# A change to a kernel

A Trainium2 kernel in Tile. Each change is traced through the code before it is run; then its result is given, and at the end why.

## The inputs

From the reference program:

~~~python
D_MODEL = 4096
BATCH = 1
SEQ = 256
DEPTH = 1
MIX_WIDTH = D_MODEL
CONV_WIDTH_CH = MIX_WIDTH // 2
ATTN_HEADS = 16
HEAD_DIM = 128
ATTN_WIDTH = ATTN_HEADS * HEAD_DIM
CONV_KERNEL = 31
DILATED_PATTERNS = ((128, 1), (512, 4), (2048, 16))
ATTN_BLOCK = 128
REL_BUCKETS = 32
REL_MAX_DISTANCE = 1024
NORM_EPS = 1e-6
LN_EPS = 1e-5
NEG_INF = -1e30
IN_SPLITS = (CONV_WIDTH_CH, CONV_WIDTH_CH, CONV_WIDTH_CH,
             ATTN_WIDTH, ATTN_WIDTH, ATTN_WIDTH, ATTN_WIDTH)
IN_WIDTH = sum(IN_SPLITS)
kernel_name = "hybrid_conformer_conv_dilated_window_attn_encoder"
_drawn_inputs = setup_inputs
def setup_inputs(seed: int = 0) -> dict:
    key = jax.random.key(seed)
    ks = jax.random.split(key, 12)
    f32 = jnp.float32
    x = jax.random.normal(ks[0], (BATCH, SEQ, D_MODEL), f32)
    norm_g = 1.0 + 0.02 * jax.random.normal(ks[1], (DEPTH, D_MODEL), f32)
    w_in = jax.random.normal(ks[2], (DEPTH, D_MODEL, IN_WIDTH), f32) * D_MODEL ** -0.5
    q_norm_g = 1.0 + 0.02 * jax.random.normal(ks[3], (DEPTH, HEAD_DIM), f32)
    k_norm_g = 1.0 + 0.02 * jax.random.normal(ks[4], (DEPTH, HEAD_DIM), f32)
    rel_bias = 0.5 * jax.random.normal(ks[5], (REL_BUCKETS, ATTN_HEADS), f32)
    conv_w = jax.random.normal(ks[6], (DEPTH, CONV_KERNEL, CONV_WIDTH_CH), f32) * CONV_KERNEL ** -0.5
    conv_b = 0.02 * jax.random.normal(ks[7], (DEPTH, CONV_WIDTH_CH), f32)
    conv_ln_g = 1.0 + 0.02 * jax.random.normal(ks[8], (DEPTH, CONV_WIDTH_CH), f32)
    conv_ln_b = 0.02 * jax.random.normal(ks[9], (DEPTH, CONV_WIDTH_CH), f32)
    w_out = jax.random.normal(ks[10], (DEPTH, MIX_WIDTH, D_MODEL), f32) * MIX_WIDTH ** -0.5
    return {"x": x, "norm_g": norm_g, "w_in": w_in, "q_norm_g": q_norm_g, "k_norm_g": k_norm_g,
            "rel_bias": rel_bias, "conv_w": conv_w, "conv_b": conv_b, "conv_ln_g": conv_ln_g,
            "conv_ln_b": conv_ln_b, "w_out": w_out}
def setup_inputs(seed=0):
    import zlib
    import numpy as np
    out = dict(_drawn_inputs(seed))
    spreads = {}
    factors = {'norm_g': 7.086,
     'q_norm_g': 8.0,
     'k_norm_g': 8.0,
     'conv_b': 5.978,
     'conv_ln_g': 8.0,
     'conv_ln_b': 8.0}
    for name, (base, spread) in spreads.items():
        noise = np.random.default_rng([zlib.crc32(name.encode()), seed]).standard_normal(out[name].shape)
        drawn = base * np.exp(spread * noise) if base else spread * noise
        out[name] = __import__('jax').numpy.asarray(drawn.astype(out[name].dtype))
    for name, factor in factors.items():
        out[name] = (out[name] * factor).astype(out[name].dtype)
    return out
~~~

## The kernel

This version passes the check below.

~~~python
import math
from collections import deque
from contextlib import ExitStack
import numpy as np
import concourse.bass as bass
import concourse.tile as tile
from concourse import mybir
from concourse.masks import make_identity
from concourse._compat import with_exitstack
F32 = mybir.dt.float32
F32R = mybir.dt.float32r
AF = mybir.ActivationFunctionType
ALU = mybir.AluOpType
AX = mybir.AxisListType
P = 128
S = 256
D = 4096
KT = D // P
NH = 16
DH = 128
CW = 2048
TAPS = 31
MID = TAPS // 2
NORM_EPS = 1e-6
LN_EPS = 1e-5
SCALE = DH ** -0.5
NEG = -1e30
RB = 32
NDEL = 2 * S
DVE_STEP, ACT_STEP = 950, 1400
AHEAD = 3
SQUARES = {(c, 2 + s): [(c, s)] for c in range(1, 7) for s in range(2)}
SQUARES |= {(1, s): [(0, s)] for s in range(2)} | {(7, s): [(7, s)] for s in range(2)}
EVAC_TABLE = {"conv": AF.Sigmoid, "agv": AF.Silu, "gate": AF.Silu}
C_VAL, C_GLU, C_GATE, C_Q, C_K, C_V, C_AG = (2048 * i for i in range(7))
def _bias_index():
    out = np.zeros((RB + 1, NDEL), np.float32)
    half, exact, dmax = RB // 2, RB // 4, 1024
    for m in range(NDEL):
        d = m - (S - 1)
        n = abs(d)
        if n < exact:
            b = n
        else:
            b = exact + int(
                np.float32(np.log(np.float32(n) / np.float32(exact)))
                / np.float32(math.log(dmax / exact))
                * np.float32(half - exact)
            )
            b = min(b, half - 1)
        b += half if d > 0 else 0
        out[b, m] = 1.0
        c = int(n <= 64) + int(n % 4 == 0 and n <= 256) + int(n % 16 == 0 and n <= 1024)
        out[RB, m] = math.log(c) if c else NEG
    return out
class Lane:
    def __init__(self, width):
        self.gens = deque()
        self.width = width
    def add(self, gen):
        self.gens.append(gen)
    def step(self, left):
        spent = 0
        for gen in list(self.gens)[: self.width]:
            if min(left) <= 0:
                break
            try:
                cost = next(gen) or 0
            except StopIteration:
                self.gens.remove(gen)
                continue
            cost = cost if isinstance(cost, tuple) else (cost, 0)
            for i in range(2):
                left[i] -= cost[i]
            spent += sum(cost)
        return spent
@with_exitstack
def layer_kernel(
    ctx: ExitStack,
    tc: tile.TileContext,
    x,
    norm_g,
    w_in,
    q_norm_g,
    k_norm_g,
    rel_bias,
    conv_w,
    conv_b,
    conv_ln_g,
    conv_ln_b,
    w_out,
    bias_index,
    out,
):
    nc = tc.nc
    xs = x[0].rearrange("(s p) d -> p s d", p=P)
    w_in, w_out = w_in[0], w_out[0]
    const = ctx.enter_context(tc.tile_pool(name="const", bufs=1))
    sb = ctx.enter_context(tc.tile_pool(name="sb", bufs=1))
    ps = ctx.enter_context(tc.tile_pool(name="ps", bufs=1, space=bass.MemoryType.PSUM))
    def t4(name):
        return sb.tile([P, 4, 256], F32, tag="c4", bufs=15, name=name)
    def t2(name):
        return sb.tile([P, 512], F32, tag="t2", bufs=6, name=name)
    def h2(name):
        return t2(name).rearrange("p (a b) -> p a b", a=2)
    def side(name):
        return ps.tile([P, 512], F32, tag="side", bufs=4, name=name)
    ident = const.tile([P, P], F32, name="ident")
    make_identity(nc, ident)
    ones = const.tile([P, P], F32, name="ones")
    nc.vector.memset(ones, 1.0 / CW)
    def transpose(dst, src):
        n = src.shape[0]
        nc.tensor.transpose(dst, src, ident[:n, :n])
    def rsqrt(src, shape, mul, eps, name):
        n = int(np.prod(shape[1:]))
        tag = "rs_small" if n <= 32 else "rs_big"
        v = sb.tile(shape, F32, tag=tag, bufs=6, name=name + "v")
        r = sb.tile(shape, F32, tag=tag, bufs=6, name=name + "r")
        t = sb.tile(shape, F32, tag=tag, bufs=6, name=name + "t")
        cost = 60 + n
        nc.vector.tensor_scalar(v, src, mul, eps, op0=ALU.mult, op1=ALU.add)
        yield cost
        nc.scalar.activation(r, v, AF.Sqrt)
        yield
        nc.vector.reciprocal(r, r)
        nc.vector.tensor_mul(t, r, r)
        yield 3 * cost
        nc.vector.tensor_mul(t, t, v)
        nc.vector.tensor_scalar(t, t, -0.5, 1.5, op0=ALU.mult, op1=ALU.add)
        nc.vector.tensor_mul(r, r, t)
        yield 3 * cost
        return r
    warm = const.tile([P, 1], F32, name="warm")
    nc.scalar.copy(warm, ones[:, 0:1])
    g_rows = const.tile([KT, P], F32, name="g_rows")
    nc.scalar.dma_start(g_rows, norm_g[0].rearrange("(r p) -> r p", p=P))
    g_cols = const.tile([P, KT], F32, name="g_cols")
    vec_cols = const.tile([P, P], F32, name="vec_cols")
    layout = {}
    def col(nm, i=0):
        return vec_cols[:, layout[nm] + i : layout[nm] + i + 1]
    n_pairs = KT // 2
    groups = []
    for cb in range(4):
        groups.append(("conv", cb, w_in, C_GLU + 512 * cb, C_VAL + 512 * cb))
    for hg in range(4):
        groups.append(("agv", hg, w_in, C_AG + 512 * hg, C_V + 512 * hg))
        groups.append(("qk", hg, w_in, C_Q + 512 * hg, C_K + 512 * hg))
    for gp in range(2):
        groups.append(("gate", gp, w_in, C_GATE + 1024 * gp, C_GATE + 1024 * gp + 512))
    n_in = len(groups)
    for og in range(4):
        groups.append(("out", og, w_out, 1024 * og, 1024 * og + 512))
    NG = len(groups)
    raw_tiles = {}
    def load_pair(j, pieces=1):
        g, jj = divmod(j, n_pairs)
        if g >= NG:
            return
        kind, idx, w, c0, c1 = groups[g]
        if kind == "out":
            jj = (jj + n_pairs // 2) % n_pairs
        rt = sb.tile([P, 2, 2, 512], F32, tag="raw", bufs=3, name=f"raw{j}")
        raw_tiles[j] = rt
        step = 2 // pieces
        for k in range(0, 2, step):
            for e, c in enumerate((c0, c1)):
                r = 256 * jj + P * k
                nc.sync.dma_start(
                    rt[:, k : k + step, e, :],
                    w[r : r + P * step, c : c + 512].rearrange("(k p) e -> p k e", p=P),
                )
            yield
    w_split = {}
    def split_w(n):
        if n >= NG * KT:
            return
        j, kk = divmod(n, 2)
        src = raw_tiles[j][:, kk].rearrange("p e c -> p (e c)")
        wh = sb.tile([P, 1024], F32R, tag="wh", bufs=AHEAD + 1, name=f"wh{n}")
        wl = sb.tile([P, 1024], F32R, tag="wl", bufs=AHEAD + 1, name=f"wl{n}")
        nc.scalar.copy(wh, src)
        nc.vector.tensor_sub(wl, src, wh.bitcast(F32))
        w_split[n] = (wh, wl)
        if kk == 1:
            del raw_tiles[j]
            list(load_pair(j + 3))
    xh, xl = {}, {}
    def new_split(k, nm):
        h = sb.tile([P, S], F32R, tag="xh", bufs=KT, name=f"{nm}h{k}")
        l = sb.tile([P, S], F32R, tag="xl", bufs=KT, name=f"{nm}l{k}")
        return h, l
    ss = const.tile([P, 2, 8], F32, name="ss")
    x_chunks = {}
    def load_x(c, lo=0, hi=512):
        if lo == 0:
            t = t4(f"x{c}").rearrange("p a b -> p (a b)")
            x_chunks[c] = t.rearrange("p (s d) -> p s d", s=2)
        nc.sync.dma_start(x_chunks[c][:, :, lo:hi], xs[:, :, 512 * c + lo : 512 * c + hi])
    def split_x(k):
        c, kk = divmod(k, 4)
        xc = x_chunks[c]
        pt = side(f"xT{k}")
        for s in range(2):
            transpose(pt[:, P * s : P * s + P], xc[:, s, P * kk : P * kk + P])
        h, l = new_split(k, "x")
        nc.scalar.activation(h, pt[:, :S], AF.Copy, scale=g_cols[:, k : k + 1])
        nc.vector.scalar_tensor_tensor(
            l, pt[:, :S], g_cols[:, k : k + 1], h.bitcast(F32), op0=ALU.mult, op1=ALU.subtract
        )
        xh[k], xl[k] = h, l
        if (c, kk) in SQUARES:
            for c2, s in SQUARES[(c, kk)]:
                junk = t2(f"junk{c2}_{s}")
                nc.scalar.activation(
                    junk, x_chunks[c2][:, s, :], AF.Square, accum_out=ss[:, s, c2 : c2 + 1]
                )
        if kk == 3 and c + 3 < 8:
            load_x(c + 3)
    state = {}
    def finish_rstd():
        tot = const.tile([P, 2], F32, name="sstot")
        nc.vector.reduce_sum(tot, ss, axis=AX.X)
        r = yield from rsqrt(tot, [P, 2], 1.0 / D, NORM_EPS, "rx")
        keep = const.tile([P, 2], F32, name="rstd")
        nc.vector.tensor_copy(keep, r)
        state["rstd"] = [keep[:, s : s + 1] for s in range(2)]
    gqk = const.tile([P, 1], F32, name="gqk")
    wT = const.tile([P, 16, 32], F32, name="wT")
    bias_dram = tc.dram_tile([NH, NDEL], F32, name="bias_dram")
    def setup_gen():
        for _ in range(8):
            yield
        rows = const.tile([P, P], F32, name="rows")
        nc.gpsimd.memset(rows, 0.0)
        r0 = 0
        for nm, src in (
            ("conv_b", conv_b),
            ("ln_g", conv_ln_g),
            ("ln_b", conv_ln_b),
            ("q_g", q_norm_g),
            ("k_g", k_norm_g),
        ):
            n = src.shape[1] // P
            nc.gpsimd.dma_start(rows[r0 : r0 + n, :], src[0].rearrange("(r p) -> r p", p=P))
            layout[nm] = r0
            r0 += n
        cwa = t4("cwa").rearrange("p a b -> p (a b)")
        cwb = t4("cwb").rearrange("p a b -> p (a b)")
        for hh, t in enumerate((cwa, cwb)):
            nc.gpsimd.memset(t, 0.0)
            nc.gpsimd.dma_start(t[0:TAPS, :], conv_w[0][:, 1024 * hh : 1024 * hh + 1024])
        for _ in range(4):
            yield
        pv = side("pvec")
        transpose(pv[:, :P], rows)
        yield
        nc.vector.tensor_copy(vec_cols, pv[:, :P])
        nc.vector.tensor_mul(gqk, col("q_g"), col("k_g"))
        yield
        pw = side("pw")
        for t in range(16):
            src = (cwa if t < 8 else cwb)[0:32, P * (t % 8) : P * (t % 8) + P]
            transpose(pw[:, 32 * t : 32 * t + 32], src)
            if t % 8 == 7:
                yield
        nc.scalar.copy(wT.rearrange("p a b -> p (a b)"), pw)
        yield
        rb = const.tile([RB + 1, NH], F32, name="rb")
        nc.gpsimd.memset(rb, 1.0)
        nc.gpsimd.dma_start(rb[0:RB, :], rel_bias)
        oh = t2("oh")
        nc.gpsimd.dma_start(oh[0 : RB + 1, :], bias_index)
        for _ in range(4):
            yield
        pb = side("pb")
        nc.tensor.matmul(pb[0:NH, :], rb, oh[0 : RB + 1, :], start=True, stop=True)
        yield
        tb = t2("tb")
        nc.scalar.copy(tb[0:NH, :], pb[0:NH, :])
        nc.gpsimd.dma_start(bias_dram, tb[0:NH, :])
        yield
    aT, cT, mixA = {}, {}, {}
    conv_ready = {}
    def backwards(ap):
        *lead, (step, n) = ap.ap
        return bass.AP(
            tensor=ap.tensor, offset=ap.offset + (n - 1) * step, ap=[*lead, [-step, n]]
        )
    def turn(tile_, name, flip=False):
        tmp = t4(name)
        src = tile_.rearrange("p a b -> p (a b)")
        flat = tmp.rearrange("p a b -> p (a b)")
        for s in range(2):
            nc.vector.transpose(flat[:, 512 * s : 512 * s + 512], src[:, 512 * s : 512 * s + 512])
            yield 620
        blocks = flat.rearrange("p (s t b x) -> p s t b x", s=2, t=4, b=4)
        dst = src.rearrange("p (t s a x) -> p s t a x", t=4, s=2, a=4)
        for b in range(4):
            for a in range(4):
                v = blocks[32 * a : 32 * a + 32, :, :, b, :]
                to = 3 - a if flip else a
                nc.scalar.copy(
                    dst[32 * b : 32 * b + 32, :, :, to, :], backwards(v) if flip else v
                )
                if a % 2 == 1:
                    yield 0, 620
    def glu_post(cb, a):
        yield
        yield from turn(a, f"turn_a{cb}")
        aT[cb] = a
        conv_ready[cb] = True
    def conv_gen(cb):
        while cb not in conv_ready:
            yield
        a = aT[cb]
        c = cT[cb] = t4(f"cT{cb}")
        for tp in range(0, 4, 2):
            for t in (tp, tp + 1):
                ch = 4 * cb + t
                nc.vector.tensor_scalar(
                    c[:, t, :], a[:, t, :], wT[:, ch, MID : MID + 1], col("conv_b", ch),
                    op0=ALU.mult, op1=ALU.add,
                )
                yield 335
            for k in range(TAPS):
                sh = k - MID
                if sh == 0:
                    continue
                lo, hi = max(0, -sh), min(S, S - sh)
                for t in (tp, tp + 1):
                    ch = 4 * cb + t
                    nc.vector.scalar_tensor_tensor(
                        c[:, t, lo:hi], a[:, t, lo + sh : hi + sh], wT[:, ch, k : k + 1],
                        c[:, t, lo:hi], op0=ALU.mult, op1=ALU.add,
                    )
                    yield 335
    def bcast4(ap):
        return bass.AP(tensor=ap.tensor, offset=ap.offset, ap=[ap.ap[0], [0, 4], [1, S]])
    def channel_mean(srcs, name):
        tot = sb.tile([P, S], F32, tag="rs_big", bufs=6, name=name + "tot")
        for i, make in enumerate(srcs):
            v = make()
            if i:
                part = sb.tile([P, S], F32, tag="rs_big", bufs=6, name=f"{name}p{i}")
            else:
                part = tot
            nc.vector.reduce_sum(part, v.rearrange("p t s -> p s t"), axis=AX.X)
            yield 1135
            if i:
                nc.vector.tensor_add(tot, tot, part)
                yield 335
        yield
        yield
        pm = side(name + "pm")
        nc.tensor.matmul(pm[:, :S], ones, tot, start=True, stop=True)
        yield
        return pm
    conv_done = {}
    def ln_gen():
        pm = yield from channel_mean([lambda cb=cb: cT[cb] for cb in range(4)], "mu")
        mu = sb.tile([P, S], F32, tag="rs_big", bufs=6, name="mu")
        nc.scalar.copy(mu, pm[:, :S])
        yield
        for cb in range(4):
            nc.vector.tensor_sub(cT[cb], cT[cb], bcast4(mu))
            yield 1135
        def square(cb):
            sq = t4(f"sq{cb}")
            nc.scalar.activation(sq, cT[cb], AF.Square)
            return sq
        pv = yield from channel_mean([lambda cb=cb: square(cb) for cb in range(4)], "va")
        r = yield from rsqrt(pv[:, :S], [P, S], 1.0, LN_EPS, "rc")
        for cb in range(4):
            nc.vector.tensor_mul(cT[cb], cT[cb], bcast4(r))
            yield 1135
        for cb in range(4):
            for t in range(4):
                ch = 4 * cb + t
                nc.scalar.activation(
                    cT[cb][:, t, :], cT[cb][:, t, :], AF.Silu,
                    bias=col("ln_b", ch), scale=col("ln_g", ch),
                )
                if t % 2 == 1:
                    yield 900
            conv_done[cb] = True
    mix_ready = {}
    def gate_post(cb, g):
        yield
        yield from turn(g, f"turn_g{cb}")
        while cb not in conv_done:
            yield
        for t in range(4):
            nc.vector.tensor_mul(cT[cb][:, t, :], cT[cb][:, t, :], g[:, t, :])
            mix_ready[NH + 4 * cb + t] = cT[cb][:, t, :]
            yield 335
    def ag_post(hg, ag):
        yield
        yield from turn(ag, f"turn_ag{hg}")
        mixA[hg] = ag
    vt, qt, kt = {}, {}, {}
    qk_ready = {}
    def qk_norm(hg):
        st = sb.tile([P, 16], F32, tag="rs_small", bufs=6, name=f"ssqk{hg}")
        both = (qt[hg], kt[hg])
        for i, src in enumerate(both):
            sq = t4(f"sq{hg}_{i}")
            nc.scalar.activation(sq, src, AF.Square)
            yield 0, 1000
            yield
            for s in range(2):
                o = 8 * i + 4 * s
                v = sq.rearrange("p a b -> p (a b)")[:, 512 * s : 512 * s + 512]
                nc.vector.reduce_sum(
                    st[:, o : o + 4], v.rearrange("p (h d) -> p h d", h=4), axis=AX.X
                )
                yield 600
        r = yield from rsqrt(st, [P, 16], 1.0 / DH, NORM_EPS, f"rqk{hg}")
        for i, src in enumerate(both):
            for s in range(2):
                v = src.rearrange("p a b -> p (a b)")[:, 512 * s : 512 * s + 512]
                v = v.rearrange("p (h d) -> p h d", h=4)
                a = r[:, 8 * i + 4 * s : 8 * i + 4 * s + 4]
                rb = bass.AP(tensor=a.tensor, offset=a.offset, ap=[a.ap[0], [1, 4], [0, DH]])
                nc.vector.tensor_mul(v, v, rb)
                yield 600
        yield from turn(qt[hg], f"turn_q{hg}", flip=True)
        yield from turn(kt[hg], f"turn_k{hg}")
        yield
        nc.vector.tensor_scalar_mul(kt[hg], kt[hg], gqk)
        yield 650
        qk_ready[hg] = True
    def head_gen(hg, hh):
        h = 4 * hg + hh
        hs = slice(DH * hh, DH * hh + DH)
        while hg not in qk_ready:
            yield
        T = sb.tile([P, 384], F32, tag="toep", bufs=2, name=f"T{h}")
        nc.gpsimd.dma_start(
            T,
            bass.AP(
                tensor=bias_dram.tensor,
                offset=bias_dram.offset + h * NDEL,
                ap=[[1, P], [1, 384]],
            ),
        )
        psc = side(f"psc{h}").rearrange("p (i j) -> p i j", i=2)
        for it in range(2):
            nc.tensor.matmul(
                psc[:, it, :], qt[hg][:, hh, P * it : P * it + P], kt[hg][:, hh, :],
                start=True, stop=True,
            )
        yield
        pr = t2(f"pr{h}")
        pi = pr.rearrange("p (i j) -> p i j", i=2)
        window = bass.AP(tensor=T.tensor, offset=T.offset + P, ap=[T.ap[0], [-P, 2], [1, 256]])
        nc.vector.scalar_tensor_tensor(pi, psc, SCALE, window, op0=ALU.mult, op1=ALU.add)
        nm = sb.tile([P, 2], F32, tag="st", bufs=8, name=f"nm{h}")
        z = sb.tile([P, 2], F32, tag="st", bufs=8, name=f"z{h}")
        nc.vector.reduce_max(nm, pi, axis=AX.X, negate=True)
        yield 1200
        for it in range(2):
            nc.scalar.activation(
                pi[:, it, :], pi[:, it, :], AF.Exp,
                bias=nm[:, it : it + 1], accum_out=z[:, it : it + 1],
            )
        yield 0, 700
        nc.vector.reciprocal(z, z)
        for it in range(2):
            nc.vector.tensor_scalar_mul(pi[:, it, :], pi[:, it, :], z[:, it : it + 1])
        yield 600
        tmp = t2(f"turn_p{h}")
        nc.vector.transpose(tmp, pr)
        yield 620
        blocks = tmp.rearrange("p (i j b x) -> p j i b x", i=2, j=2, b=4)
        dst = pr.rearrange("p (j i a x) -> p j i a x", j=2, i=2, a=4)
        for b in range(4):
            for a in range(4):
                nc.scalar.copy(
                    dst[32 * b : 32 * b + 32, :, :, 3 - a, :],
                    backwards(blocks[32 * a : 32 * a + 32, :, :, b, :]),
                )
            yield 0, 800
        yield
        pT = pr.rearrange("p (j i) -> p j i", j=2)
        po = side(f"po{h}")
        for jt in range(2):
            nc.tensor.matmul(
                po[:, :S], vt[hg][:, jt, hs], pT[:, jt, :], start=jt == 0, stop=jt == 1
            )
        yield
        m = mixA[hg][:, hh, :]
        nc.vector.tensor_mul(m, m, po[:, :S])
        mix_ready[h] = m
        yield 400
    mh, ml = {}, {}
    progress = {"in": -1}
    def mix_split_gen():
        for kk in range(KT):
            while not (kk in mix_ready and progress["in"] >= kk + 2):
                yield
            h, l = new_split(kk, "m")
            src = mix_ready[kk]
            nc.scalar.copy(h, src)
            nc.vector.tensor_sub(l, src, h.bitcast(F32))
            mh[kk], ml[kk] = h, l
            yield 335
    fg, mix_lane, conv_lane = Lane(3), Lane(1), Lane(1)
    fg.add(setup_gen())
    for cb in range(4):
        conv_lane.add(conv_gen(cb))
    conv_lane.add(ln_gen())
    mix_lane.add(mix_split_gen())
    left = [0, 0]
    def pump():
        for i, quota in enumerate((DVE_STEP, ACT_STEP)):
            left[i] = min(left[i] + quota, quota)
        mix_lane.step(left)
        fg.step(left)
        for _ in range(8):
            if not conv_lane.step(left):
                break
    xr_tiles = {}
    def evacuate(g, e, accs):
        kind, idx = groups[g][:2]
        rstd = state.get("rstd")
        if kind == "out":
            for s in range(2):
                t = xr_tiles[(g, e)][:, s, :]
                nc.vector.tensor_add(t, t, accs[s])
                c = groups[g][3 + e]
                eng = nc.sync if g == NG - 1 else nc.gpsimd
                eng.dma_start(out[0][P * s : P * s + P, c : c + 512], t)
            return
        if kind == "conv" and e == 1:
            pair = state["sig"]
        else:
            tile_ = t4(f"{kind}{idx}_{e}")
            pair = tile_.rearrange("p a b -> p (a b)").rearrange("p (s c) -> p s c", s=2)
        for s in range(2):
            t = pair[:, s, :]
            if kind == "conv" and e == 0:
                nc.scalar.activation(t, accs[s], AF.Sigmoid, scale=rstd[s])
                state["sig"], state["sig_tile"] = pair, tile_
            elif kind == "conv":
                nc.vector.scalar_tensor_tensor(t, accs[s], rstd[s], t, op0=ALU.mult, op1=ALU.mult)
            elif kind == "gate" or (kind == "agv" and e == 0):
                nc.scalar.activation(t, accs[s], AF.Silu, scale=rstd[s])
            elif s == 0:
                nc.vector.tensor_scalar_mul(t, accs[s], rstd[s])
            else:
                nc.scalar.activation(t, accs[s], AF.Copy, scale=rstd[s])
        if kind == "conv" and e == 1:
            fg.add(glu_post(idx, state["sig_tile"]))
        elif kind == "gate":
            fg.add(gate_post(2 * idx + e, tile_))
        elif kind == "agv" and e == 0:
            fg.add(ag_post(idx, tile_))
        elif kind == "agv":
            vt[idx] = pair
        elif kind == "qk" and e == 0:
            qt[idx] = tile_
        elif kind == "qk":
            kt[idx] = tile_
            fg.add(qk_norm(idx))
            for hh in range(4):
                fg.add(head_gen(idx, hh))
    accs = {}
    def products(n, e, part):
        g, k = divmod(n, KT)
        if k == 0 and part == 0:
            accs[(g, e)] = [
                ps.tile([P, 512], F32, tag="acc", bufs=4, name=f"acc{g}_{e}_{s}") for s in range(2)
            ]
        if g < n_in:
            h, l = xh[k], xl[k]
        else:
            while k not in mh:
                pump()
            h, l = mh[k], ml[k]
        w = w_split[n][part][:, 512 * e : 512 * e + 512]
        for s in range(2):
            a = accs[(g, e)][s]
            hs, ls = h[:, P * s : P * s + P], l[:, P * s : P * s + P]
            if part == 0:
                nc.tensor.matmul(a, hs, w, start=k == 0, stop=False)
                nc.tensor.matmul(a, ls, w, start=False, stop=False)
            else:
                nc.tensor.matmul(a, hs, w, start=False, stop=k == KT - 1)
        if part == 1:
            if k == KT - 1:
                evacuate(g, e, accs.pop((g, e)))
            if e == 1:
                del w_split[n]
    load_x(0, 0, P)
    first = load_pair(0, pieces=2)
    next(first)
    load_x(0, P, 2 * P)
    list(first)
    load_x(0, 2 * P, 512)
    second = load_pair(1, pieces=2)
    next(second)
    load_x(1, 0, P)
    list(second)
    load_x(1, P, 512)
    list(load_pair(2))
    load_x(2)
    spin = side("spin")
    def spin_up(n):
        for _ in range(n):
            nc.tensor.matmul(spin[:, :P], ones, ones, start=True, stop=True)
    spin_up(5)
    pg = side("pg")
    transpose(pg[:, :KT], g_rows)
    nc.vector.tensor_copy(g_cols, pg[:, :KT])
    split_x(0)
    split_w(0)
    spin_up(4)
    split_x(1)
    for n in range(NG * KT):
        g, k = divmod(n, KT)
        if g == n_in - 1:
            progress["in"] = k
        elif g >= n_in:
            progress["in"] = KT + 2
        if groups[g][0] == "out" and k in (8, 12):
            e = (k - 8) // 4
            c = groups[g][3 + e]
            t = t4(f"xr{g}_{e}").rearrange("p a b -> p (a b)").rearrange("p (s c) -> p s c", s=2)
            nc.gpsimd.dma_start(t, xs[:, :, c : c + 512])
            xr_tiles[(g, e)] = t
        products(n, 0, 0)
        if n == 0:
            split_w(1)
            products(n, 0, 1)
            split_x(2)
            split_w(2)
            split_x(3)
            split_w(3)
            rstd_steps = finish_rstd()
        else:
            if k == KT - 1:
                products(n, 0, 1)
            if k > 0:
                products(n - 1, 1, 0)
                products(n - 1, 1, 1)
            if n + 3 < KT and n > 1:
                split_x(n + 3)
            split_w(n + AHEAD)
            if k < KT - 1:
                products(n, 0, 1)
            else:
                products(n, 1, 0)
                products(n, 1, 1)
            if n == 1:
                split_x(n + 3)
        if k == KT - 3 and groups[g][0] in EVAC_TABLE:
            nc.scalar.activation(warm, ones[:, 0:1], EVAC_TABLE[groups[g][0]])
        if 26 <= n <= 28:
            next(rstd_steps)
        elif n == 29:
            list(rstd_steps)
        pump()
_BIAS_INDEX = _bias_index()
_INS = [
    "x", "norm_g", "w_in", "q_norm_g", "k_norm_g", "rel_bias", "conv_w", "conv_b",
    "conv_ln_g", "conv_ln_b", "w_out",
]
_OUT = ((1, S, D), "float32")
def kernel(**inputs):
    import concourse.bacc as _bacc
    from concourse.bass_utils import run_bass_kernel_spmd as _run
    nc = _bacc.Bacc("TRN2", target_bir_lowering=False, num_devices=1)
    arrays, args = {}, []
    feed = {name: inputs[name] for name in _INS}
    feed["bias_index"] = _BIAS_INDEX
    for name, a in feed.items():
        a = np.ascontiguousarray(a)
        arrays[f"in_{name}_dram"] = a
        args.append(
            nc.dram_tensor(
                f"in_{name}_dram", a.shape, mybir.dt.from_np(a.dtype), kind="ExternalInput"
            ).ap()
        )
    args.append(
        nc.dram_tensor(
            "out_dram", _OUT[0], mybir.dt.from_np(np.dtype(_OUT[1])), kind="ExternalOutput"
        ).ap()
    )
    with tile.TileContext(nc) as tc, tc.manual_schedule():
        layer_kernel(tc, *args)
    r = _run(nc, [arrays], core_ids=[0])
    return r.results[0]["out_dram"]
~~~

## The check

Each version is built for the chip and then run in the instruction-level simulator with its race detector on. The run must end, and the outputs must be finite and agree with the reference within bounds. A version can fail by a data race, a semaphore race, a deadlock, NaN or inf, wrong values, a read of memory that it has not written, or a refusal by the build. The simulator fills memory that was never written with NaN and refuses most reads of bytes that still belong to an earlier tile. Tile gives a tile its slot at its first write; tiles of one tag take their slots in the order in which the code first writes them, while other ready work may be reordered; a deadlock over slots is found when the kernel is built.

## Change 1, to the kernel above

~~~diff
--- before.py
+++ after.py
@@ -29,6 +29,7 @@
 NDEL = 2 * S
 DVE_STEP, ACT_STEP = 950, 1400
 AHEAD = 3
+RAW = 4
 SQUARES = {(c, 2 + s): [(c, s)] for c in range(1, 7) for s in range(2)}
 SQUARES |= {(1, s): [(0, s)] for s in range(2)} | {(7, s): [(7, s)] for s in range(2)}
 EVAC_TABLE = {"conv": AF.Sigmoid, "agv": AF.Silu, "gate": AF.Silu}
@@ -99,7 +100,7 @@
     sb = ctx.enter_context(tc.tile_pool(name="sb", bufs=1))
     ps = ctx.enter_context(tc.tile_pool(name="ps", bufs=1, space=bass.MemoryType.PSUM))
     def t4(name):
-        return sb.tile([P, 4, 256], F32, tag="c4", bufs=15, name=name)
+        return sb.tile([P, 4, 256], F32, tag="c4", bufs=13, name=name)
     def t2(name):
         return sb.tile([P, 512], F32, tag="t2", bufs=6, name=name)
     def h2(name):
@@ -162,7 +163,7 @@
         kind, idx, w, c0, c1 = groups[g]
         if kind == "out":
             jj = (jj + n_pairs // 2) % n_pairs
-        rt = sb.tile([P, 2, 2, 512], F32, tag="raw", bufs=3, name=f"raw{j}")
+        rt = sb.tile([P, 2, 2, 512], F32, tag="raw", bufs=RAW, name=f"raw{j}")
         raw_tiles[j] = rt
         step = 2 // pieces
         for k in range(0, 2, step):
@@ -186,7 +187,7 @@
         w_split[n] = (wh, wl)
         if kk == 1:
             del raw_tiles[j]
-            list(load_pair(j + 3))
+            list(load_pair(j + RAW))
     xh, xl = {}, {}
     def new_split(k, nm):
         h = sb.tile([P, S], F32R, tag="xh", bufs=KT, name=f"{nm}h{k}")
@@ -244,14 +245,14 @@
             ("k_g", k_norm_g),
         ):
             n = src.shape[1] // P
-            nc.gpsimd.dma_start(rows[r0 : r0 + n, :], src[0].rearrange("(r p) -> r p", p=P))
+            nc.sync.dma_start(rows[r0 : r0 + n, :], src[0].rearrange("(r p) -> r p", p=P))
             layout[nm] = r0
             r0 += n
         cwa = t4("cwa").rearrange("p a b -> p (a b)")
         cwb = t4("cwb").rearrange("p a b -> p (a b)")
         for hh, t in enumerate((cwa, cwb)):
             nc.gpsimd.memset(t, 0.0)
-            nc.gpsimd.dma_start(t[0:TAPS, :], conv_w[0][:, 1024 * hh : 1024 * hh + 1024])
+            nc.sync.dma_start(t[0:TAPS, :], conv_w[0][:, 1024 * hh : 1024 * hh + 1024])
         for _ in range(4):
             yield
         pv = side("pvec")
@@ -270,9 +271,9 @@
         yield
         rb = const.tile([RB + 1, NH], F32, name="rb")
         nc.gpsimd.memset(rb, 1.0)
-        nc.gpsimd.dma_start(rb[0:RB, :], rel_bias)
+        nc.sync.dma_start(rb[0:RB, :], rel_bias)
         oh = t2("oh")
-        nc.gpsimd.dma_start(oh[0 : RB + 1, :], bias_index)
+        nc.sync.dma_start(oh[0 : RB + 1, :], bias_index)
         for _ in range(4):
             yield
         pb = side("pb")
@@ -280,7 +281,7 @@
         yield
         tb = t2("tb")
         nc.scalar.copy(tb[0:NH, :], pb[0:NH, :])
-        nc.gpsimd.dma_start(bias_dram, tb[0:NH, :])
+        nc.sync.dma_start(bias_dram, tb[0:NH, :])
         yield
     aT, cT, mixA = {}, {}, {}
     conv_ready = {}
@@ -438,7 +439,7 @@
         while hg not in qk_ready:
             yield
         T = sb.tile([P, 384], F32, tag="toep", bufs=2, name=f"T{h}")
-        nc.gpsimd.dma_start(
+        nc.sync.dma_start(
             T,
             bass.AP(
                 tensor=bias_dram.tensor,
@@ -531,8 +532,7 @@
                 t = xr_tiles[(g, e)][:, s, :]
                 nc.vector.tensor_add(t, t, accs[s])
                 c = groups[g][3 + e]
-                eng = nc.sync if g == NG - 1 else nc.gpsimd
-                eng.dma_start(out[0][P * s : P * s + P, c : c + 512], t)
+                nc.sync.dma_start(out[0][P * s : P * s + P, c : c + 512], t)
             return
         if kind == "conv" and e == 1:
             pair = state["sig"]
@@ -607,6 +607,7 @@
     load_x(1, P, 512)
     list(load_pair(2))
     load_x(2)
+    list(load_pair(3))
     spin = side("spin")
     def spin_up(n):
         for _ in range(n):
@@ -629,7 +630,7 @@
             e = (k - 8) // 4
             c = groups[g][3 + e]
             t = t4(f"xr{g}_{e}").rearrange("p a b -> p (a b)").rearrange("p (s c) -> p s c", s=2)
-            nc.gpsimd.dma_start(t, xs[:, :, c : c + 512])
+            nc.sync.dma_start(t, xs[:, :, c : c + 512])
             xr_tiles[(g, e)] = t
         products(n, 0, 0)
         if n == 0:
~~~

### Trace

1. The hunks in order.
 - `RAW = 4` is a new constant.
 - `t4`: tag `c4` goes from 15 slots to 13, at 4·256·4 = 4 KiB per partition each.
 - Tag `raw` goes from 3 slots to `RAW`, at 2·2·512·4 = 8 KiB each, and `load_pair(j + 3)` becomes `load_pair(j + RAW)`.
 - The setup loads (`rows`, `cwa`/`cwb`, `rb`, `oh`), the store to `bias_dram`, the per-head load of `T`, the output stores of all but the last group (already on `nc.sync`) and the `xr` loads move from `nc.gpsimd` to `nc.sync`.
 - `list(load_pair(3))` is added to the prologue.

2. Space. `raw` grows by 8192 bytes and `c4` shrinks by 2·4096 = 8192 bytes. The net change is zero, so the build has no new reason to run out.

3. Raw indices. The prologue loads pairs 0, 1, 2 and now 3. When `split_w(n)` ends pair 0 (n = 1), it calls `load_pair(4)`; the end of pair 1 calls `load_pair(5)`. No pair is skipped or loaded twice. At the end, `if g >= NG: return` stops j = 288 and above. `raw4` is the fifth tile on four slots, and both readers of `raw0` are traced before `list(load_pair(j + RAW))`. No gap here.

4. Moved DMAs. They are plain float32 copies with no cast, accumulation or transpose, and the Trainium skill's DMA page gives plain loads and stores to SP. Does `T` read `bias_dram` before the store lands? Sharing the sync queue does not by itself order a read after a write: the same page says a dependent DMA needs the first one's completion semaphore. Both accesses name the `bias_dram` tile, whose read-after-write Tile tracks and waits on. The memsets on `rows`, `cwa` and `rb` remain on gpsimd and precede DMAs into the same tiles, a tracked write-after-write.

5. Can the sync queue block itself? A raw load waits for split readers traced earlier, and an output store waits for an earlier `tensor_add`. Every such wait points backwards in the traced order. What remains is whether some slot wait points forwards, which depends on `c4`.

6. Live `c4` tiles at the start. Chunks x0, x1, x2 are loaded. At k = 3 `load_x(3)` is traced while `SQUARES` still reads chunk 0 at k = 4, 5, so four are live; `cwa` and `cwb` are made at n = 8, beside three chunks, and make five. Thirteen slots suffice.

7. Long-lived tiles later. `cT[0..3]` are four tiles, last needed by `gate_post` and the mix split. `mixA[0..3]` are the four `agv` e = 0 tiles, read last in `mix_split_gen`. That generator requires `progress["in"] >= kk + 2`, and `progress["in"]` leaves −1 only at g = n_in − 1 = 13, that is, n ≥ 416. Before then all eight stay live once made. The conv sources `a` are gone by then: conv costs about 4·4·31·335 = 166160 units at 950 a pump, LN about 30000 more, and earlier foreground work about 69000, against about 360000 available by n = 415.

8. Last attention group. Group 10 makes `vt[3]` at n = 351; group 11 makes `qt[3]` and `kt[3]` at n = 383 and adds `qk_norm(3)` and four heads to `fg`. These three tiles are needed until the heads run, and a head loops on `while hg not in qk_ready`. So from n = 383 at least 4 + 4 + 3 = 11 tiles are held.

9. How far can `qk_norm(3)` get? `pump` calls `fg.step(left)` once, and `Lane.step` does one `next(gen)` per generator. The yields are 8 for squares and sums, 4 in `rsqrt`, 4 for the scalings, 10 for `turn_q3` (2 transposes, 8 copy yields), 10 for `turn_k3`, then 2. `turn_k3` thus occupies steps 27 to 36, and `qk_ready` is set on resumption 39. Between n = 383 and n = 414 there are 32 pumps, so at best step 32 has run at n = 415, inside `turn_k3`. The `tmp` of that turn still has copies to be read: 12 live.

10. The gate evacuation. Group 12 ends at n = 415. `products(n, 0, 1)` evacuates e = 0 into a fresh `t4("gate0_0")`: 13 live. `products(n, 1, 1)` evacuates e = 1 into `t4("gate0_1")`: a fourteenth. No tile is released in between, because no pump is called there. Both gate tiles must survive for `gate_post`.

11. Could a slower `qk_norm(3)` avoid the count? Stuck in `turn_q3` or in a square, its temporary is live just the same. Between the two turns, 13 would be held after the gates, and `turn_k3` would then ask for a fourteenth while the `mixA` tiles are unread; `mixA[0]` is first fully read at n = 421. Only a large lag into steps without a temporary would get past n = 415, and such a lag implies other pressure, as next.

12. An earlier point shows the same. At n = 383 the heads of hg = 2 have had 64 pumps, against about 39 for `qk_norm(2)`, 13 for three heads and 13 for the fourth. If head 3 is unfinished, then 4 + 4 + (v2, q2, k2) + (v3, q3, k3) = 14, and `turn_ag3` makes 15. That agrees with the old `bufs=15`.

13. Does the wait close a cycle? `gate0_1` is first written by `nc.scalar.activation(t, accs[s], AF.Silu, ...)`, and the slot it needs is freed by `nc.scalar.copy` instructions of `turn_k3`, traced later on the same engine. The context is opened with `tc.manual_schedule()`, whose name indicates that traced order is kept; its body is not printed. In that order ScalarE waits for its own later copies. If the builder could move those ready copies ahead, the slot would free, which is the one way out.

14. Weighing. Space, raw indices, operands and the moved DMAs hold. The fault is `c4`: 14 live tiles on 13 slots at n = 415 at the latest, possibly already at n = 383. It does not depend on timing, so the build should meet a slot wait that nothing earlier can satisfy. The forecast is a deadlock found at build; the doubt is whether ready work may overtake.

Verdict before the run: it deadlocks (chance of passing: 12 in 100).

### Result

The version deadlocked.

~~~text
DeadlockException: Deadlock detected!
Tile gate0_1_9280 (needed by I-9281, InstActivation from kernel.py::550) is waiting for a slot of tag 'c4' of pool 'sb' (bufs=13); all of that tag's slots are held by agv0_0_3688, agv1_0_5053, agv2_0_6496, agv3_0_7891, agv3_1_7910, cT0_1244, cT1_2203, cT2_3203, cT3_4167, gate0_0_9261, qk3_0_8635, qk3_1_8654, turn_k3_9154.
Tile raw213_9295 (needed by I-9296, InstDMACopy from kernel.py::172) is waiting for a slot of tag 'raw' of pool 'sb' (bufs=4); all of that tag's slots are held by raw209_9131, raw210_9170, raw211_9208, raw212_9248.
Tile acc13_1_0_9306 (needed by I-9308, InstMatmult from kernel.py::588) is waiting for a slot of tag 'acc' of pool 'ps' (bufs=4); all of that tag's slots are held by acc12_1_0_8681, acc12_1_1_8682, acc13_0_0_9285, acc13_0_1_9286.
If the tiles on a line above must be live at the same time, raise bufs= for their tag or give some of them another tag.
  line 693, in kernel: with tile.TileContext(nc) as tc, tc.manual_schedule():
~~~

## Trying a fix

Step 10 found it: `gate0_1` is the fourteenth `c4` tile. The thirteen holders are `agv0_0` to `agv3_0`, `agv3_1`, `cT0` to `cT3`, `qk3_0`, `qk3_1`, `turn_k3` and `gate0_0`. The `raw213` and `acc13_1_0` lines likely follow from this stall.

~~~diff
--- before.py
+++ after.py
@@ -29,5 +29,5 @@
 NDEL = 2 * S
 DVE_STEP, ACT_STEP = 950, 1400
-AHEAD = 3
+AHEAD = 2
 RAW = 4
 SQUARES = {(c, 2 + s): [(c, s)] for c in range(1, 7) for s in range(2)}
@@ -101,5 +101,5 @@
     ps = ctx.enter_context(tc.tile_pool(name="ps", bufs=1, space=bass.MemoryType.PSUM))
     def t4(name):
-        return sb.tile([P, 4, 256], F32, tag="c4", bufs=13, name=name)
+        return sb.tile([P, 4, 256], F32, tag="c4", bufs=15, name=name)
     def t2(name):
         return sb.tile([P, 512], F32, tag="t2", bufs=6, name=name)
@@ -640,5 +640,4 @@
             split_w(2)
             split_x(3)
-            split_w(3)
             rstd_steps = finish_rstd()
         else:
~~~

Fifteen `c4` slots served this same order of `c4` writes before the change. Their 8192 bytes come from `wh` and `wl`, each one 4096-byte slot fewer, so the total stays and four `raw` slots remain. At step n the splits n, n+1 and n+2 are live once n-1 is consumed: three on three slots. Dropping `split_w(3)` lets n = 1 make that split, once. The doubt is a fault in the moved DMAs that the deadlock hid. Chance of passing: 90 in 100.

The patched version passed the check.

The run confirms that fifteen `c4` slots end the deadlock and that the prologue and loop work with `AHEAD = 2`; it does not test fourteen, and the patched version was not run on a chip. The patch cures the fault and keeps four `raw` slots and the moved DMAs. It gives up one stage of split look-ahead, one `wh` and one `wl` slot, and takes back the `c4` cut.

## Why change 1 failed

The rule is that a new first write waits until the last use of the old tile in its slot has completed, so that last use must be able to complete without the write. Here the turn's remaining `nc.scalar.copy` reads are traced behind the gate's `nc.scalar.activation`, on the same engine, with no `pump()` between the two gate evacuations. Before the change `bufs=15` left room for both gate tiles beside the turn temporary.

On a chip. The build stops while the instructions are being ordered, so no program exists and nothing reaches a chip.

The trace in hindsight. The forecast was right. Steps 8 to 10 decided it. Step 12 is false where it says that n = 383 "shows the same": `qk3_0` and `qk3_1`, the tiles first written there, are among the holders, and the stop is at `gate0_1`. Its fourteen can also overcount: head 3's score matmuls, its first traced step, are the last reads of `qt[2]` and `kt[2]`, so a head that is unfinished past that step holds only `vt[2]`. Step 14 repeats the point with "possibly already at n = 383". Step 13 rested on an unprinted `manual_schedule` body; the result settles that no reordering freed the slot.

To carry over. When a change takes slots from a shared tag to pay for another buffer, count the tiles of that tag that are live at each first write, above all where groups overlap, and check whether a release that the write needs can complete without it. A release traced behind the waiting write on the same engine, where that engine's traced order is kept, as here under `tc.manual_schedule()`, is one case where it cannot.
